# A change to a kernel

A Trainium2 kernel in raw Bass. Each change is traced through the code before it is run; then its result is given, and at the end why.

## The inputs

From the reference program:

~~~python
D_MODEL = 2048
BATCH = 1
SEQ = 1024
DEPTH = 1
CHUNK = 64
Q_BLOCK = 128
N_MIXERS = 4
BRANCH = D_MODEL
EPS = 1e-6
NEG_INF = -1e30
DIFF_V_DIM = 256
DIFF_HEADS = BRANCH // DIFF_V_DIM
DIFF_QK_DIM = DIFF_V_DIM // 2
BAND_HEAD_DIM = 64
BAND_HEADS = BRANCH // BAND_HEAD_DIM
BAND_PAST_CHUNKS = 8
BAND_PAST = BAND_PAST_CHUNKS * CHUNK
BAND_LEN = BAND_PAST + CHUNK
REL_CLIP = 256
FOX_HEAD_DIM = 128
FOX_HEADS = BRANCH // FOX_HEAD_DIM
POOL_WINDOWS = (2, 4, 8, 16)
POOL_GROUP = BRANCH // len(POOL_WINDOWS)
kernel_name = "hybrid_interleaved_streaming_encoder"
_drawn_inputs = setup_inputs
def setup_inputs(seed: int = 0) -> dict:
    key = jax.random.key(seed)
    ks = jax.random.split(key, 24)
    f32 = jnp.float32
    def nrm(k, shape, scale):
        return jax.random.normal(k, shape, f32) * scale
    D, W = D_MODEL, BRANCH
    return {
        "x": nrm(ks[0], (BATCH, SEQ, D), 1.0),
        "c": nrm(ks[1], (BATCH, D), 1.0),
        "ada_w": nrm(ks[2], (DEPTH, D, 3 * D), 0.5 * D ** -0.5),
        "ada_b": nrm(ks[3], (DEPTH, 3 * D), 0.02),
        "norm_pre": 1.0 + nrm(ks[4], (DEPTH, D), 0.05),
        "norm_post": 1.0 + nrm(ks[5], (DEPTH, D), 0.05),
        "diff_w_in": nrm(ks[6], (D, 4 * W), D ** -0.5),
        "diff_w_out": nrm(ks[7], (W, D), W ** -0.5),
        "diff_lambda_q1": nrm(ks[8], (DIFF_QK_DIM,), 0.1),
        "diff_lambda_k1": nrm(ks[9], (DIFF_QK_DIM,), 0.1),
        "diff_lambda_q2": nrm(ks[10], (DIFF_QK_DIM,), 0.1),
        "diff_lambda_k2": nrm(ks[11], (DIFF_QK_DIM,), 0.1),
        "diff_subln": 1.0 + nrm(ks[12], (DIFF_V_DIM,), 0.05),
        "band_w_in": nrm(ks[13], (D, 4 * W), D ** -0.5),
        "band_w_out": nrm(ks[14], (W, D), W ** -0.5),
        "band_rel_bias": nrm(ks[15], (BAND_HEADS, 2 * REL_CLIP + 1), 0.5),
        "fox_w_in": nrm(ks[16], (D, 4 * W + FOX_HEADS), D ** -0.5),
        "fox_w_out": nrm(ks[17], (W, D), W ** -0.5),
        "fox_forget_bias": 2.0 + nrm(ks[18], (FOX_HEADS,), 0.5),
        "pool_w_in": nrm(ks[19], (D, 2 * W), D ** -0.5),
        "pool_w_out": nrm(ks[20], (W, D), W ** -0.5),
        "pool_group_w": nrm(ks[21], (len(POOL_WINDOWS), POOL_GROUP, POOL_GROUP), POOL_GROUP ** -0.5),
        "pool_scale": 1.0 + nrm(ks[22], (W,), 0.1),
    }
def setup_inputs(seed=0):
    import zlib
    import numpy as np
    out = dict(_drawn_inputs(seed))
    spreads = {}
    factors = {'norm_pre': 3.249,
     'norm_post': 3.669,
     'diff_lambda_q1': 6.293,
     'diff_lambda_k1': 8.0,
     'diff_lambda_q2': 6.444,
     'diff_lambda_k2': 5.28,
     'diff_subln': 4.149}
    for name, (base, spread) in spreads.items():
        noise = np.random.default_rng([zlib.crc32(name.encode()), seed]).standard_normal(out[name].shape)
        drawn = base * np.exp(spread * noise) if base else spread * noise
        out[name] = __import__('jax').numpy.asarray(drawn.astype(out[name].dtype))
    for name, factor in factors.items():
        out[name] = (out[name] * factor).astype(out[name].dtype)
    return out
~~~

## The kernel

This version passes the check below. Parts that the changes do not touch are left out, as marked.

~~~python
from contextlib import ExitStack
import concourse.bass as bass
from concourse import mybir
F32 = mybir.dt.float32
F32R = mybir.dt.float32r
ALU = mybir.AluOpType
ACT = mybir.ActivationFunctionType
AX = mybir.AxisListType
P = 128
EPS = 1e-6
LAMBDA_INIT = 0.8 - 0.6
MASKED = -1e30
CHUNK = 64
def build(nc, x, c, ada_w, ada_b, norm_pre, norm_post, w_in, w_out, lq1, lk1, lq2, lk2, subln, out):
    _, SEQ, D = x.shape
    VD = subln.shape[0]
    HEADS = D // VD
    KT = D // P
    TT = SEQ // P
    HALF = SEQ // 2
    HT = HALF // P
# ... lines 22 to 25 left out
    LH = HEADS - 1
    UK = 4
    UNITS = KT // UK
    KP = KT // 2
    KB = KP // 2
    PARTS_IN = 4
    GP = PARTS_IN * HEADS
    NP = 7
    NA = GP * NP
    NALL = 2 * NA
# ... lines 36 to 38 left out
    P1, P2, P6, P5, P7, P3, P4 = range(NP)
    C11, C12, C22, C21 = range(4)
    BLOCK = {P2: C11, P7: C22, P3: C12, P4: C21}
    ORDER = (C11, C22, C12, C21)
    AT = {P2: 0, P7: 1, P3: 2, P4: 3}
    PART = (2, 0, 1, 3)
    SPREAD = [(2, 1)] * 4 + [(3, 1)] * 4
    assert sum(map(sum, SPREAD)) == PARTS_IN * NP and len(SPREAD) == NB
# ... lines 47 to 52 left out
    assert PREP0 + 4 * PREP < NA - 14
    GC = HALF
    GROUPS = D // GC
    OUTS = 2 * GROUPS * KT
    REG = OUTS - KT
    END = [(G + 1) * KT - 1 for G in range(2 * GROUPS)]
    STREAM = list(range(REG - KT)) + [u for k in range(KT) for u in (REG - KT + k, REG + k)]
# ... lines 60 to 71 stand in the diff
        def sem(name):
            return ctx.enter_context(nc.semaphore(name))
        base = [nc.sbuf_base]
        def at(name, shape, dt, where=None):
            size = 4
            for n in shape[1:]:
                size *= n
            off = base[0] if where is None else where[0]
            off = (off + 31) // 32 * 32
            t = nc.alloc_sbuf_tensor_at(name, shape, dt, offset=off)
            (base if where is None else where)[0] = off + size
            return t
# ... lines 84 to 99 left out
        rsx = at("rsx", [P, TT], F32)
        yss = at("yss", [P, HT, GROUPS], F32)
# ... lines 102 to 109 stand in the diff
        e1 = at("e1", [P, 2, KB, HALF], F32R)
        x1 = at("x1", [P, KP, TT, P], F32, [x1_at[0]])
        x2 = at("x2", [P, KP, TT, P], F32, [x1_at[0]])
        junk_at = [base[0]]
        blk.append(at("blk4", [P, 2, KB, HALF], F32R))
# ... lines 115 to 117 left out
        assert base[0] == hT_at[0] + 2 * KT * SEQ * 4
        ring_at = [base[0]]
        ring = at("ring", [P, RING, 2, KB, P], F32R)
        s_at = [base[0]]
        sums = at("sums", [P, 4, KB, P], F32)
        cc_at = [base[0]]
        cc = at("cc", [P, CCR, HALF], F32)
        cc_low = at("cc_low", [P, CCR, HALF], F32R, [cc_at[0]])
        mod_row = at("mod_row", [P, AC], F32, [cc_at[0]])
        tA = at("tA", [P, 4, HALF], F32, [cc_at[0] + HALF * 4])
        z5_at = [base[0]]
        x2s = at("x2s", [P, TT, D // 2], F32, [base[0]])
        blk.append(at("blk5", [P, 2, KB, HALF], F32R))
        blk.append(at("blk6", [P, 2, KB, HALF], F32R))
        k_sb = at("k_sb", [P, 4, SEQ], F32R, z5_at)
        v_sb = at("v_sb", [P, TT, 2, VD], F32R, z5_at)
        assert z5_at[0] == base[0]
        slotA = blk
        slotB = [e0, e1] + blk[:5]
        z6 = base[0]
        a_at = [z6]
        ada = at("ada", [P, 4, 2, AC], F32, a_at)
        h32_at = [a_at[0]]
        acc = at("acc", [P, 2, 2, AC], F32, a_at)
        h32 = at("h32", [P, 2, SEQ], F32, h32_at)
# ... lines 143 to 148 stand in the diff
        aT_hi = at("aT_hi", [P, NB, P], F32R, prob_at)
        aT_lo = at("aT_lo", [P, NB, P], F32R, prob_at)
        ev_at = [z_at[0]]
        ev = at("ev", [P, 4, HALF], F32R, z_at)
        evf = at("evf", [P, 4, HALF], F32, ev_at)
        q_sb = at("q_sb", [P, 4, P], F32R, z_at)
        z_sb = at("z_sb", [P, 2, P], F32, z_at)
        o_sb = at("o_sb", [P, VD], F32, z_at)
        osq = at("osq", [P, VD], F32, z_at)
        ozf = at("ozf", [P, 2, P], F32, z_at)
        oz = at("oz", [P, 2, 2, P], F32R, z_at)
        nmax = at("nmax", [P, 2], F32, z_at)
        lsum = at("lsum", [P, 2], F32, z_at)
        rinv = at("rinv", [P, 2], F32, z_at)
        coef = at("coef", [P, 1], F32, z_at)
        oss = at("oss", [P, 1], F32, z_at)
# ... lines 165 to 175 stand in the diff
        w_raw = at("w_raw", [P, 4, UK, P], F32, s_at)
        ysq = at("ysq", [P, GC], F32, cc_at)
        wl_at = [cc_at[0]]
        y_sb = at("y_sb", [P, HT, D], F32, cc_at)
        x_sb = at("x_sb", [P, HT, D], F32, cc_at)
        wl_hi = at("wl_hi", [P, KT, GC], F32R, wl_at)
        wl_lo = at("wl_lo", [P, KT, GC], F32R, wl_at)
        for used in (base, a_at, b_at, z_at, cc_at, wl_at):
            assert used[0] <= nc.sbuf_usable_end, (used[0], nc.sbuf_usable_end)
        ps = ctx.enter_context(nc.psum_tensor("ps", [P, 8, HALF], F32))
        Y, OB, SC, VX = 2, 3, 4, 7
        def dram(name, shape):
            return nc.dram_tensor(name, shape, F32, kind="Internal").ap()
        d_dr = dram("d_dr", [GP, 4, P, HALF])
        h_dr = dram("h_dr", [NP, P, 2, KB, HALF])
        q_dr = dram("q_dr", [HEADS * 4, P, SEQ])
        k_dr = dram("k_dr", [HEADS * 4, P, SEQ])
        v_dr = dram("v_dr", [HEADS * SEQ, 2, VD])
        z_dr = dram("z_dr", [HEADS * 2, P, SEQ])
        oz_dr = dram("oz_dr", [2, KT, P, SEQ])
# ... lines 196 to 209 left out
        mod_sum_ok = sem("mod_sum_ok")
        xT_mm, h_ev, h_sum, h_hi = sem("xT_mm"), sem("h_ev"), sem("h_sum"), sem("h_hi")
# ... lines 212 to 217 stand in the diff
        prod, ev_a, ev_d = sem("prod"), sem("ev_a"), sem("ev_d")
        d_st = [sem(f"d_st{i}") for i in range(CCR)]
# ... lines 220 to 231 left out
        oz7_ok, y_moved = sem("oz7_ok"), sem("y_moved")
        oz_ld = [sem(f"oz_ld{i}") for i in range(2 * UNITS)]
        wo_in = [sem(f"wo_in{i}") for i in range(4)]
        wo_hi_ok, wo_split, wo_used = sem("wo_hi_ok"), sem("wo_split"), sem("wo_used")
        gpb_in, xh_in = sem("gpb_in"), sem("xh_in")
        last_done = sem("last_done")
        out_done, y_ok, yss_ok = sem("out_done"), sem("y_ok"), sem("yss_ok")
        yms_ok, yr1, yrs_ok, fin, out_st = sem("yms_ok"), sem("yr1"), sem("yrs_ok"), sem("fin"), sem("out_st")
# ... lines 240 to 243 left out
        def group_of(i):
            if i < GP:
                return i
            return PART[(i - GP) % PARTS_IN] * HEADS + (i - GP) // PARTS_IN
        def head_part(i):
            return (i - GP) // PARTS_IN, PART[(i - GP) % PARTS_IN]
# ... lines 250 to 298 left out
        def _(sp):
# ... lines 300 to 321 left out
            def load_raw(i):
                if i >= 2:
                    sp.wait_ge(w_ok, NP * (i - 2) + P4 + 1)
# ... lines 325 to 331 left out
            def load_partial(i, b):
                buf, old = buffer_of(i, b), before_in[i, b]
                if old[0] < GP:
# ... lines 335 to 340 left out
            def store(i, pi):
                h, part = head_part(i)
                b, o = BLOCK[pi], AT[pi]
                m, half = (0, 0, 1, 1)[b], (0, 1, 1, 0)[b]
                buf = buffer_of(i, b)
                tok = slice(half * HALF, (half + 1) * HALF)
                sp.wait_ge(*split_done(i, o))
                if part == 3:
                    sp.dma_start(z_dr[h * 2 + m, :, tok], cc[:, buf]).then_inc(stored[o], 32)
                    return
                for s, src in enumerate((ev[:, o], cc_low[:, buf])):
                    if part == 2:
                        dst = v_dr[h * SEQ + half * HALF:h * SEQ + (half + 1) * HALF].rearrange("(t p) s d -> p t s d", p=P)
                        sp.dma_start(dst[:, :, s, m * P:(m + 1) * P],
                                     src.rearrange("p (t d) -> p t d", t=HT).bitcast(F32)).then_inc(stored[o], 16)
                    else:
                        sp.dma_start((q_dr, k_dr)[part][h * 4 + m * 2 + s, :, tok], src.bitcast(F32)).then_inc(stored[o], 16)
            def load_qk(h, qb):
                a = h * NB + qb
                if qb == 0:
                    for e in range(4):
                        sp.wait_ge(stored[e], (h * 4 + 3) * 32)
                if a > 0:
                    sp.wait_ge(s_done, a * 2)
                else:
                    sp.wait_ge(prod, NA)
                tok = slice(qb * P, (qb + 1) * P)
                hd = slice(h * 4, h * 4 + 4)
                sp.dma_start(q_sb[:, :, :].bitcast(F32), q_dr[hd, :, tok].rearrange("s p n -> p s n")).then_inc(q_ld, 16)
                sp.dma_start(k_sb[:, :, tok].bitcast(F32), k_dr[hd, :, tok].rearrange("s p n -> p s n")).then_inc(k_ld, 16)
            def load_v(h, qb):
# ... lines 372 to 377 left out
                sp.dma_start(v_sb[:, qb].bitcast(F32),
                             v_dr[h * SEQ + qb * P:h * SEQ + (qb + 1) * P]).then_inc(v_ld[qb % 2], 16)
# ... lines 380 to 410 left out
            def store_blk(z):
                j, y = divmod(z, NP)
                sp.wait_ge(h_lo_p, z + 1)
# ... lines 414 to 426 stand in the diff
                    load_raw(i + 2)
                if n >= 2 and (n - 2) % NP in BLOCK:
# ... lines 429 to 434 left out
                    sp.wait_ge(gp_cp, 1)
                    sp.dma_start(gp_dr[:, :], gpT[0:KT, :]).then_inc(gp_st, 16)
# ... lines 437 to 445 stand in the diff
            def slot(n):
                i, pi = divmod(n, NP)
                if n < NA + 2:
                    store_partial((n - 2) // NP, (n - 2) % NP)
                if n == NA + 1:
                    load_partial(GP, C22)
                if n == NA + 2:
# ... lines 453 to 458 stand in the diff
                    if w >= NA and w % NP in BLOCK and w == n - 1 - lag(w):
                        store(*divmod(w, NP))
                for w in (n - 5, n - 4):
                    if w >= NA and w % NP in BLOCK and w == n - 3 - lag(w):
                        f, b = w // NP, BLOCK[w % NP]
                        nxt = {C11: (f + 1, C12), C12: (f + 1, C21), C22: (f + 1, C22), C21: (f + 2, C11)}[b]
                        assert before_in[nxt] == (f, b) if nxt[0] < 2 * GP else True
                        if nxt[0] < 2 * GP:
                            load_partial(*nxt)
            def load_wo(n):
                if n < OUTS:
# ... lines 470 to 474 left out
                    sp.dma_start(w_raw[:, n % 4],
                                 w_out[k * P:(k + 1) * P, g * GC:(g + 1) * GC].rearrange("p (a c) -> p a c", c=P),
                                 ).then_inc(wo_in[n % 4], 16)
# ... lines 478 to 492 stand in the diff
                if n == NA + 26:
                    load_qk(0, 0)
                slot(n)
            n = NA + PARTS_IN * NP
            for h in range(1, HEADS):
                for qb in range(NB):
                    a = (h - 1) * NB + qb
# ... lines 500 to 508 stand in the diff
                        if n == NALL - 3:
                            for j in range(4):
# ... lines 511 to 516 stand in the diff
            OZ_AT = {(0, 1): (2, 0), (0, 2): (2, 1), (1, 1): (3, 0), (1, 2): (3, 1)}
            u = 4
            for qb in range(NB):
                load_v(LH, qb)
                for i in range(3):
# ... lines 522 to 524 left out
                    if (qb, i) in OZ_AT:
                        load_oz_first(*OZ_AT[qb, i])
                    if i == 0:
                        if qb + 1 < NB:
                            load_qk(LH, qb + 1)
                        if qb == 0:
                            for pi in (P3, P4):
                                store(2 * GP - 1, pi)
                        if qb >= NB - UNITS:
                            sp.wait_ge(oz_st, LH * NB * 32)
                            load_oz(1, 0, qb - NB + UNITS)
                        if qb == 3:
                            sp.wait_ge(prod, NALL)
# ... lines 538 to 540 left out
                        if qb == 0:
                            store_oz(LH - 1, NB - 1)
                        load_z(LH, qb)
# ... lines 544 to 551 stand in the diff
                r = (half * HT + t) * P
                if half:
                    for e in range(PARTS):
# ... lines 555 to 561 stand in the diff
            moved = u - 4
            last0 = END[GROUPS - 1]
            n = u
            for u in range(moved, REG):
                for _ in range(2 if u + 4 >= REG - KT else 1):
                    load_wo(n)
                    n += 1
# ... lines 569 to 575 stand in the diff
                    else:
                        load_x(0, e - UNITS)
# ... lines 578 to 587 left out
            sp.wait_ge(out_st, (HT + HT * PARTS) * 16)
        @block.gpsimd
        def _(pool):
# ... lines 591 to 600 left out
            for t in range(TT):
                col = slice(t, t + 1)
# ... lines 603 to 608 left out
            def add_w(i, which):
# ... lines 610 to 617 left out
                one, two = ((a21, a22), (sums[:, 0], a11), (a11, a21), (sums[:, 1], a12))[which]
                TTP(sums[:, which], one, two, ALU.add).then_inc(s_ok, 1)
# ... lines 620 to 638 left out
            def slot(n):
                i, pi = divmod(n, NP)
                if n - 1 >= NA and (n - 1) % NP in BLOCK:
                    f, fp = divmod(n - 1, NP)
                    h, part = head_part(f)
                    if part == 1:
# ... lines 645 to 647 left out
                        TTP(cc_low[:, buf], cc[:, buf], ev[:, o].bitcast(F32), ALU.subtract).then_inc(post_p, 1)
# ... lines 649 to 679 left out
        def _(act):
# ... lines 681 to 686 left out
            def high_w(m):
# ... lines 688 to 695 left out
                if m >= RING:
                    act.wait_ge(prod, m - RING + 1)
# ... lines 698 to 712 left out
            def modulate(y):
                js, q = divmod(y, 4)
                k, half = 2 * js + q // 2, q % 2
# ... lines 716 to 727 left out
            for j in range(4):
# ... lines 729 to 733 left out
                def high_h(y):
# ... lines 735 to 740 left out
                    A(slotA[(P1, P2, P3, P5, P7, P6, P4)[y]][:, 0, j], src, ACT.Copy).then_inc(h_hi, 1)
# ... lines 742 to 749 left out
            def first_out(n):
# ... lines 751 to 753 left out
                act.wait_ge(prod, n + 1)
                if uses[i, b] > 1:
                    act.wait_ge(d_st[buf], 16 * (uses[i, b] - 1))
                A(cc[:, buf], ps[:, bank_of(i, pi)], ACT.Copy, scale=-1.0 if pi == P4 else 1.0).then_inc(ev_a, 1)
# ... lines 758 to 778 left out
            def post_high(n):
# ... lines 780 to 782 left out
                if i > GP:
                    act.wait_ge(stored[o], 32 * (i - GP))
                src = cc[:, buffer_of(i, b)]
                if part == 2:
                    act.wait_ge(vt_mm, 4 * h + o + 1)
                    A(ev[:, o], ps[:, VX], ACT.Copy).then_inc(post_hi, 1)
                else:
                    act.wait_ge(*read_out(i, pi))
                    if part == 3:
                        A(evf[:, o], src, ACT.Tanh, scale=0.5).then_inc(post_hi, 1)
                    else:
                        A(ev[:, o], src, ACT.Copy, scale=QKSCALE if part == 0 else 1.0).then_inc(post_hi, 1)
            def slot_w(n):
                if n == NA:
                    first_out(NA - 1)
                if n + LOOK < NALL:
                    high_w(n + LOOK)
            def posts(n):
                for w in (n - 2, n - 1):
                    if w >= NA and w % NP in BLOCK and w == n - lag(w):
# ... lines 803 to 809 left out
                  bias=nmax[:, m:m + 1], accum_out=lsum[:, m:m + 1]).then_inc(exp_done, 1)
            def oz_high(h, qb):
# ... lines 812 to 818 stand in the diff
                        act.wait_ge(oz_st, a * 32)
                A(dst, ozf[:, :, :], ACT.Copy).then_inc(oz_hi_ok, 1)
            def aT_high(h, qb):
                for half, (b, e) in enumerate(halves(qb)):
                    act.wait_ge(t_done, turned(h * NB + qb, half))
                    A(aT_hi[:, b:e], ps[:, SC + half].rearrange("p (n c) -> p n c", c=P)[:, 0:e - b],
# ... lines 825 to 834 left out
            def split_next(u):
                n = u + 1
                if n < REG:
                    act.wait_ge(wo_in[POS[n] % 4], (POS[n] // 4 + 1) * 16)
                    if n < 2:
                        act.wait_ge(prod, NALL - 1)
# ... lines 841 to 843 left out
                if REG - KT <= n < REG:
# ... lines 845 to 848 left out
                    A(wl_hi[:, m - REG].rearrange("p (a c) -> p a c", c=P), w_raw[:, POS[m] % 4],
                      ACT.Copy).then_inc(wo_hi_ok, 1)
            for n in range(NA, NA + PARTS_IN * NP):
# ... lines 852 to 875 left out
            def y_square(G, t):
# ... lines 877 to 881 left out
                A(ysq[:, :], ps[:, OUT_BANK[t]], ACT.Square, accum_out=yss[:, t, G % GROUPS:G % GROUPS + 1]).then_inc(yss_ok, 1)
# ... lines 883 to 922 left out
        def _(dve):
            V = nc.vector
            TTV, STT = V.tensor_tensor, V.scalar_tensor_tensor
            dve.wait_ge(c_e, 1)
            V.tensor_scalar(cexp[:, :], cexp[:, :], 1.0, None, ALU.add).then_inc(c_ok, 1)
            dve.wait_ge(c_ok, 1)
            V.reciprocal(cexp[:, :], cexp[:, :]).then_inc(c_ok, 1)
            dve.wait_ge(c_ok, 2)
            TTV(cact[:, :], craw[:, :], cexp[:, :], ALU.mult).then_inc(c_ok, 1)
            dve.wait_ge(cols_t, 1)
            V.tensor_copy(cols[:, 0:R_LAM + 4], ps[:, OB, 0:R_LAM + 4]).then_inc(cols_ok, 1)
            dve.wait_ge(cols_ok, 1)
            TTV(lamp[:, 0:1], cols[:, R_LAM:R_LAM + 1], cols[:, R_LAM + 1:R_LAM + 2], ALU.mult).then_inc(lam_p, 1)
            TTV(lamp[:, 1:2], cols[:, R_LAM + 2:R_LAM + 3], cols[:, R_LAM + 3:R_LAM + 4], ALU.mult).then_inc(lam_p, 1)
            V.tensor_scalar(sub8[:, :], cols[:, R_SUB:R_SUB + 2], (1.0 - LAMBDA_INIT) / 2, None, ALU.mult).then_inc(cols_ok, 1)
            dve.wait_ge(lam_e, 1)
            TTV(lam[:, 2:3], lam[:, 1:2], lam[:, 0:1], ALU.subtract).then_inc(lam_ok, 1)
            dve.wait_ge(lam_ok, 1)
            V.tensor_scalar(lam[:, 3:4], lam[:, 2:3], -LAMBDA_INIT, None, ALU.add).then_inc(lam_ok, 1)
            def low_w(m):
# ... lines 943 to 947 left out
                TTV(ring[:, slot_, 1], src, ring[:, slot_, 0].bitcast(F32), ALU.subtract).then_inc(w_ok, 1)
# ... lines 949 to 964 left out
            for t in range(TT):
                dve.wait_ge(x_rs, t + 1)
                V.tensor_scalar(x1[:, :, t, :], x1[:, :, t, :], rsx[:, t:t + 1], None, ALU.mult).then_inc(x_sc, 1)
            for ch in range(4):
# ... lines 969 to 973 left out
                TTV(mod[:, k:k + 2], ps[:, SC, 0:2], cols[:, R_B + k:R_B + k + 2], ALU.add).then_inc(mod_sum_ok, 1)
# ... lines 975 to 979 left out
                def low_h(y):
# ... lines 981 to 983 left out
                    dst = slotA[(P1, P2, P3, P5, P7, P6, P4)[y]]
                    TTV(dst[:, 1, ch], src, dst[:, 0, ch].bitcast(F32), ALU.subtract).then_inc(h_lo_d, 1)
# ... lines 986 to 996 left out
            def first_out(n):
# ... lines 998 to 1000 left out
                dve.wait_ge(prod, n + 1)
                dve.wait_ge(ev_a, 4 * i + {P2: 1, P3: 2, P7: 3}[pi])
                if pi == P7:
                    STT(buf, bank, -1.0, buf, ALU.mult, ALU.subtract).then_inc(ev_d, 1)
                else:
                    TTV(buf, bank, buf, ALU.add).then_inc(ev_d, 1)
            def ada_row(w):
# ... lines 1008 to 1015 left out
                dst, src = acc[:, ch % 2, g % 2], ada[:, s % 4, w % 2]
# ... lines 1017 to 1022 left out
            def mod_cols(w):
                dve.wait_ge(mod_mm, w + 1)
                if w < 4:
                    k = 2 * (4 + w)
                    TTV(mod[:, k:k + 2], ps[:, OB, 0:2], cols[:, R_B + k:R_B + k + 2], ALU.add).then_inc(mod_sum_ok, 1)
# ... lines 1028 to 1032 left out
                else:
                    k = 2 * KT + 4 * (w - 4)
                    TTV(mod[:, k:k + 4], ps[:, OB, 0:4], cols[:, R_B + k:R_B + k + 4], ALU.add).then_inc(mod_ok, 1)
# ... lines 1036 to 1039 left out
            for n in range(NA):
# ... lines 1041 to 1049 left out
                if n == ADA0 + 16 * MODS + 6:
                    dve.wait_ge(gp_mm, 1)
                    V.tensor_copy(gpT[0:KT, :], ps[0:KT, OB, 0:P]).then_inc(gp_cp, 1)
                if 0 <= n - SCALE0 < TT:
# ... lines 1054 to 1056 left out
                    V.tensor_scalar(x2[:, :, t, :], x2[:, :, t, :], rsx[:, t:t + 1], None, ALU.mult).then_inc(x_sc, 1)
# ... lines 1058 to 1060 left out
            def take(n):
# ... lines 1062 to 1064 left out
                dve.wait_ge(prod, n + 1)
                if pi in (P1, P6, P5, P4):
                    dve.wait_ge(d_ld[buffer_of(i, b)], 16 * loads[i, b])
                else:
                    dve.wait_ge(ev_d, 3 * GP + NP * (i - GP) + {P2: P1, P7: P5, P3: P6}[pi] + 1)
# ... lines 1070 to 1096 left out
            def posts(n):
                for w in (n - 2, n - 1):
                    if w >= NA and w % NP in BLOCK and w == n - lag(w):
                        post_low(w)
            def maxes(h, qb, m):
# ... lines 1102 to 1105 left out
                V.memset(ps[0:CHUNK, bank + qb // HT, qb % HT * P + CHUNK:(qb % HT + 1) * P], MASKED).then_inc(masked, 1)
                dve.wait_ge(masked, a * 2 + m + 1)
                V.tensor_reduce(out=nmax[:, m:m + 1], in_=ps[:, bank:bank + 2].rearrange("p b n -> p (b n)")[:, 0:n],
                                axis=AX.X, op=ALU.max, negate=True).then_inc(max_done, 1)
            def out_scale(h, qb):
# ... lines 1111 to 1114 left out
                V.tensor_scalar(o_sb[:, :], ps[:, OB, 0:VD], ofac[:, 0:1], None, ALU.mult).then_inc(o_ok, 1)
            def gate(h, qb):
# ... lines 1117 to 1121 left out
                for m in range(2):
                    i = STT(ozf[:, m], ps[:, OB, VD + m * P:VD + (m + 1) * P], sub8[:, m:m + 1],
                            z_sb[:, m], ALU.mult, ALU.mult)
                i.then_inc(ozf_ok, 1)
            def oz_low(h, qb):
# ... lines 1127 to 1134 stand in the diff
            def combine(h, qb):
                a = h * NB + qb
                n = (qb + 1) * P
                dve.wait_ge(exp_done, a * 2 + 2)
                V.reciprocal(rinv[:, :], lsum[:, :]).then_inc(rinv_ok, 1)
# ... lines 1140 to 1144 left out
            def aT_low(h, qb):
                for half, (b, e) in enumerate(halves(qb)):
                    dve.wait_ge(at_hi_ok, turned(h * NB + qb, half))
                    TTV(aT_lo[:, b:e], ps[:, SC + half].rearrange("p (n c) -> p n c", c=P)[:, 0:e - b],
# ... lines 1149 to 1151 left out
            for n in range(NA, NA + PARTS_IN * NP):
# ... lines 1153 to 1155 left out
            n = NA + PARTS_IN * NP
# ... lines 1157 to 1183 left out
            def y_scale(G, t):
                half, g = G // GROUPS, G % GROUPS
# ... lines 1186 to 1198 stand in the diff
                dve.wait_ge(yss_ok, G * HT + tiles.stop)
                V.tensor_reduce(out=yms[:, tiles], in_=yss[:, tiles, :], axis=AX.X, op=ALU.add).then_inc(yms_ok, 1)
            def finish(half, t):
# ... lines 1202 to 1213 stand in the diff
                    STT(r, y, yrs[:, t:t + 1], r, ALU.mult, ALU.add).then_inc(fin, 1)
            def split_next(u):
                n = u + 1
                if n < REG:
                    dve.wait_ge(wo_hi_ok, POS[n] + 1)
                    TTV(w_lo[:, n % 2], w_raw[:, POS[n] % 4], w_hi[:, n % 2].bitcast(F32),
                        ALU.subtract).then_inc(wo_split, 1)
                if REG - KT <= n < REG:
                    m = n + KT
                    dve.wait_ge(wo_hi_ok, POS[m] + 1)
                    if m == REG:
                        dve.wait_ge(out_st, HT * 16)
                    TTV(wl_lo[:, m - REG].rearrange("p (a c) -> p a c", c=P), w_raw[:, POS[m] % 4],
                        wl_hi[:, m - REG].rearrange("p (a c) -> p a c", c=P).bitcast(F32),
                        ALU.subtract).then_inc(wo_split, 1)
            def tiles_done(u):
# ... lines 1230 to 1232 left out
                if u == END[GROUPS - 1] + 1:
                    y_rms(GROUPS - 1, slice(0, HT))
# ... lines 1235 to 1237 left out
            for qb in range(NB):
                n0, n1, n2 = SLOTS[qb]
                last = (LH, qb - 1) if qb else (LH - 1, NB - 1)
# ... lines 1241 to 1246 left out
                out_scale(*last)
# ... lines 1248 to 1253 left out
                gate(*last)
                combine(LH, qb)
                oz_low(*last)
# ... lines 1257 to 1271 left out
            gate(LH, NB - 1)
            oz_low(LH, NB - 1)
# ... lines 1274 to 1283 stand in the diff
                y_scale(2 * GROUPS - 1, t)
                finish(1, t)
        @block.tensor
        def _(pe):
            MM, TR = nc.tensor.matmul, nc.tensor.transpose
# ... lines 1289 to 1293 left out
            def x_turn(y):
                js, q = divmod(y, 4)
                k, half = 2 * (js % 4) + q // 2, q % 2
# ... lines 1297 to 1309 left out
                for t in range(HT):
                    i = TR(ps[:, X_BANK[q] if js < 4 else VX, t * P:(t + 1) * P], src[:, k, half * HT + t], ident[:, :])
# ... lines 1312 to 1327 left out
            def three(dst, a_hi, a_lo, b_hi, b_lo, start, stop):
                MM(dst, a_hi, b_hi, start=start, stop=False, skip_group_check=True)
                MM(dst, a_hi, b_lo, start=False, stop=False, skip_group_check=True)
                return MM(dst, a_lo, b_hi, start=False, stop=stop, skip_group_check=True)
            def begin(j):
                for pi in EARLY_PRODUCTS:
# ... lines 1334 to 1336 left out
                    three(ps[:, bank_of(0, pi)], ring[:, pi, 0, j], ring[:, pi, 1, j],
# ... lines 1338 to 1349 left out
            def product(n):
                i, pi = divmod(n, NP)
                pe.wait_ge(w_ok, n + 1)
                if pi == P1 and i >= 2:
                    pe.wait_ge(*read_out(i - 2, P4))
                elif pi == P2 and i:
                    pe.wait_ge(*read_out(i - 1, P3))
                elif pi == P6:
                    pe.wait_ge(*read_out(i, P1))
                elif pi == P5:
                    pe.wait_ge(*read_out(i, P2))
# ... lines 1361 to 1364 left out
                elif pi == P4:
                    pe.wait_ge(*read_out(i, P7))
                if n == NP:
                    pe.wait_ge(*read_out(0, P3))
                if i == 0:
# ... lines 1370 to 1376 stand in the diff
                                 at_[:, 0, j], at_[:, 1, j], first and j == 0, j == KB - 1)
                last.then_inc(prod, 1)
            for n in range(NA):
# ... lines 1380 to 1393 left out
            def slot(n):
                if n - 2 >= NA and (n - 2) % NP in BLOCK:
# ... lines 1396 to 1401 left out
            def v_turn(i, pi):
# ... lines 1403 to 1407 left out
                for t in range(HT):
                    last = TR(ps[:, VX, t * P:(t + 1) * P], cc[:, buffer_of(i, b), t * P:(t + 1) * P], ident[:, :])
                last.then_inc(vt_mm, 1)
            def scores(h, qb, m):
# ... lines 1412 to 1423 left out
                for b in range(0, n, HALF):
                    e = min(b + HALF, n)
                    dst = ps[:, bank + b // HALF, 0:e - b]
                    last = three(dst, q_sb[:, 2 * m], q_sb[:, 2 * m + 1], k_sb[:, 2 * m, b:e], k_sb[:, 2 * m + 1, b:e], True, True)
                last.then_inc(s_done, 1)
            def turn(h, qb):
                a = h * NB + qb
                pe.wait_ge(comb_done, a + 1)
                for b in range(qb + 1):
                    last = TR(ps[:, SC + b // HT, (b % HT) * P:(b % HT + 1) * P], prob[:, 0, b * P:(b + 1) * P], ident[:, :])
                    if b == qb or b == HT - 1:
                        last.then_inc(t_done, 1)
            def weighted(h, qb):
# ... lines 1437 to 1440 left out
                for b in range(qb + 1):
                    if b % HT == 0:
                        pe.wait_ge(at_done, turned(a, b // HT))
                    last = three(ps[:, OB, 0:VD], aT_hi[:, b], aT_lo[:, b], v_sb[:, b, 0], v_sb[:, b, 1], b == 0, b == qb)
                last.then_inc(pv_done, 1)
            def o_turn(h, qb):
                a = h * NB + qb
                pe.wait_ge(o_ok, a + 1)
                for m in range(2):
                    last = TR(ps[:, OB, VD + m * P:VD + (m + 1) * P], o_sb[:, m * P:(m + 1) * P], ident[:, :])
                last.then_inc(oT_done, 1)
            def before(a):
                return divmod(a - 1, NB)
            for n in range(NA, NA + PARTS_IN * NP):
                slot(n)
            n = NA + PARTS_IN * NP
# ... lines 1457 to 1472 left out
            def tick(u):
                G, k = divmod(u, KT)
                half = G // GROUPS
                if G % GROUPS == 0 and k % UK == 0:
                    pe.wait_ge(oz_ld[half * UNITS + k // UK], 2 * 16)
                if G % GROUPS == 0 and k == KT - 2:
                    pe.wait_ge(oz7_ok, (half + 1) * HT)
                pe.wait_ge(wo_split, POS[u] + 1)
                b_hi = w_hi[:, u % 2].rearrange("p a c -> p (a c)")
                b_lo = w_lo[:, u % 2].rearrange("p a c -> p (a c)")
                for t in range(HT):
                    if u == 0:
                        if t == 0:
                            pe.wait_ge(ev_d, 3 * GP + NP * GP)
# ... lines 1487 to 1493 stand in the diff
            u = 0
            for qb in range(NB):
# ... lines 1496 to 1513 left out
            for t in range(HT):
                pe.wait_ge(y_ok, (2 * GROUPS - 2) * HT + t + 1)
                tok = slice((HT + t) * P, (HT + t + 1) * P)
# ... lines 1517 to 1523 stand in the diff
def kernel(**inputs):
    import numpy as _np
# ... lines 1526 to 1538 left out
~~~

## The check

Each version is built for the chip and then run in the instruction-level simulator with its race detector on. The run must end, and the outputs must be finite and agree with the reference within bounds. A version can fail by a data race, a semaphore race, a deadlock, NaN or inf, wrong values, a read of memory that it has not written, or a refusal by the build. The simulator fills memory that was never written with NaN and refuses most reads of bytes that still belong to an earlier tile.

## Change 1, to the kernel above

~~~diff
--- before.py
+++ after.py
@@ -60,12 +60,13 @@
     POS = {u: n for n, u in enumerate(STREAM)}
     SLOTS = [(1, 1, 1), (1, 1, 1), (1, 1, 1), (1, 1, 1), (1, 1, 2), (2, 2, 2), (2, 2, 2), (2, 2, 2)]
     assert sum(map(sum, SLOTS[:HT])) + SLOTS[HT][0] < KT - 2
-    PARTS = 4
+    PARTS = UNITS
     EARLY = 2
     OUT_BANK = (0, 1, 2, 7)
     X_BANK = (3, 5, 6, 7)
     EARLY_PRODUCTS = (0, 1, 3)
     ADA_RING = 6
+    assert GC == UK * P
     assert END[EARLY] >= sum(map(sum, SLOTS)) > END[EARLY - 1]
     ctx = ExitStack()
     with ctx:
@@ -102,8 +103,6 @@
         yms = at("yms", [P, HT], F32)
         yrs = at("yrs", [P, HT], F32)
         hT_at = [(base[0] + 31) // 32 * 32]
-        tail_at = [hT_at[0]]
-        late_at = [hT_at[0]]
         blk = [at(f"blk{i}", [P, 2, KB, HALF], F32R) for i in range(4)]
         x1_at = [base[0]]
         e0 = at("e0", [P, 2, KB, HALF], F32R)
@@ -143,6 +142,7 @@
         b_at = [z6]
         tB = at("tB", [P, 4, HALF], F32, b_at)
         stg = at("stg", [P, 2, 2, HALF], F32R, b_at)
+        e2 = at("e2", [P, 2, KB, HALF], F32R, [z6])
         z_at = [z6]
         prob_at = [z6]
         prob = at("prob", [P, 2, SEQ], F32, z_at)
@@ -165,11 +165,12 @@
         oms = at("oms", [P, 1], F32, z_at)
         orr = at("orr", [P, 1], F32, z_at)
         ofac = at("ofac", [P, 1], F32, z_at)
-        hT_hi = at("hT_hi", [P, KT, SEQ], F32R, tail_at)
-        yx_at = [tail_at[0]]
-        hT_lo = at("hT_lo", [P, KT, SEQ], F32R, tail_at)
-        yx = at("yx", [P, KT, SEQ], F32, yx_at)
-        x_late = at("x_late", [P, KT, SEQ], F32, late_at)
+        PLACES = ((4, 5), (0, 1), (2, 3), (6, 7))
+        place = [[hT_at[0] + q * UK * SEQ * 4 for q in two] for two in PLACES]
+        hT_hi = [at(f"hT_hi{j}", [P, UK, SEQ], F32R, [place[j][0]]) for j in range(UNITS)]
+        hT_lo = [at(f"hT_lo{j}", [P, UK, SEQ], F32R, [place[j][1]]) for j in range(UNITS)]
+        yx = [at(f"yx{j}", [P, UK, SEQ], F32, [place[j][1]]) for j in range(UNITS)]
+        x_late = [at(f"x_late{j}", [P, UK, SEQ], F32, [place[j][0]]) for j in range(UNITS)]
         w_hi = at("w_hi", [P, 2, UK, P], F32R, ring_at)
         w_lo = at("w_lo", [P, 2, UK, P], F32R, ring_at)
         gpb = at("gpb", [P, D], F32, ring_at)
@@ -212,6 +213,7 @@
         h_lo_p, h_lo_d = sem("h_lo_p"), sem("h_lo_d")
         stg_st = [sem("stg_st0"), sem("stg_st1")]
         blk_in = [sem(f"blk_in{i}") for i in range(NP)]
+        blk_late = sem("blk_late")
         gp_ok, gp_mm, gp_cp, gp_st = sem("gp_ok"), sem("gp_mm"), sem("gp_cp"), sem("gp_st")
         raw_in = [sem("raw_in0"), sem("raw_in1")]
         s_ok, w_hi_ok, w_ok = sem("s_ok"), sem("w_hi_ok"), sem("w_ok")
@@ -414,13 +416,14 @@
                 op = (P1, P2, P3, P5, P7, P6, P4)[y]
                 sp.dma_start(h_dr[op, :, :, j], stg[:, z % 2].bitcast(F32)).then_inc(stg_st[z % 2], 16)
             def load_blk(op):
-                if op < 2:
+                if op in (P1, P2, P4):
                     for e in range(2):
                         sp.wait_ge(stg_st[e], 16 * 14)
                     sp.wait_ge(xT_mm, 32)
                 else:
                     sp.wait_ge(prod, NA - NP + op - 1)
-                sp.dma_start(slotB[op][:, :, :, :].bitcast(F32), h_dr[op]).then_inc(blk_in[op], 16)
+                dst = e2 if op == P4 else slotB[op]
+                sp.dma_start(dst[:, :, :, :].bitcast(F32), h_dr[op]).then_inc(blk_in[op], 16)
             for n in range(NA):
                 i, pi = divmod(n, NP)
                 if pi == P3:
@@ -437,9 +440,9 @@
                 j, r = divmod(n - PREP0 - 5, PREP)
                 if 0 <= j < 4 and r < NP:
                     store_blk(j * NP + r)
-                if n in (NA - 22, NA - 20):
-                    load_blk((n - NA + 22) // 2)
-                if n > NA - 6:
+                if n in (NA - 22, NA - 20, NA - 18):
+                    load_blk((P1, P2, P4)[(n - NA + 22) // 2])
+                if NA - 6 < n < NA - 1:
                     load_blk(n - NA + 7)
                 if NA - 3 <= n < NA - 1:
                     load_partial(GP, (C11, C12)[n - NA + 3])
@@ -453,6 +456,9 @@
                     load_partial(GP, C21)
                 if n == NA + 3:
                     load_partial(GP + 1, C11)
+                if n == NA + 10:
+                    sp.wait_ge(prod, NA - 2)
+                    sp.dma_start(slotB[P4][:, :, :, :].bitcast(F32), h_dr[P4]).then_inc(blk_late, 16)
                 if pi == P3 and i + 2 < 2 * GP:
                     load_raw(i + 2)
                 for w in (n - 3, n - 2):
@@ -478,15 +484,15 @@
             def load_oz(half, s, j):
                 tok = slice(half * HALF, (half + 1) * HALF)
                 kts = slice(j * UK, min((j + 1) * UK, KT - 2))
-                sp.dma_start((hT_hi, hT_lo)[s][:, kts, tok].bitcast(F32),
+                sp.dma_start((hT_hi, hT_lo)[s][j][:, 0:kts.stop - kts.start, tok].bitcast(F32),
                              oz_dr[s, kts, :, tok].rearrange("k p n -> p k n")).then_inc(oz_ld[half * UNITS + j], 16)
             def load_oz_first(j, s):
                 if (j, s) == (UNITS - 1, 1):
                     sp.wait_ge(w_ok, NALL)
                 else:
-                    at_product = {(0, 1): 0, (1, 1): 1, (0, 0): 2, (1, 0): 3, (2, 0): 4, (3, 0): 5, (2, 1): 6}[j, s]
+                    at_product = 2 * j + s
                     sp.wait_ge(prod, NALL - NP + at_product + 1)
-                if (j, s) == (0, 1):
+                if (j, s) == (0, 0):
                     sp.wait_ge(oz_st, ((LH - 1) * NB + HT) * 32)
                 load_oz(0, s, j)
             for n in range(NA, NA + PARTS_IN * NP):
@@ -500,9 +506,8 @@
                     load_v(h - 1, qb)
                     load_qk(*divmod(a + 1, NB))
                     if a + 1 == LH * NB:
+                        load_oz_first(0, 0)
                         load_oz_first(0, 1)
-                        load_oz_first(1, 1)
-                        load_oz_first(0, 0)
                     for _ in range(sum(SPREAD[qb])):
                         slot(n)
                         n += 1
@@ -511,6 +516,7 @@
                                 load_wo(j)
                     if a + 1 == LH * NB:
                         load_oz_first(1, 0)
+                        load_oz_first(1, 1)
                     load_z(h - 1, qb)
                     if a:
                         store_oz(*before(a))
@@ -544,8 +550,9 @@
             def load_x(half, t):
                 r = (half * HT + t) * P
                 if half:
-                    sp.dma_start(x_late[:, :, t * P:(t + 1) * P],
-                                 x[0, r:r + P, :].rearrange("p (k c) -> p k c", c=P)).then_inc(xh_in, 16)
+                    for j in range(UNITS):
+                        sp.dma_start(x_late[j][:, :, t * P:(t + 1) * P],
+                                     x[0, r:r + P, j * GC:(j + 1) * GC].rearrange("p (k c) -> p k c", c=P)).then_inc(xh_in, 16)
                 else:
                     sp.dma_start(x_sb[:, t], x[0, r:r + P, :]).then_inc(xh_in, 16)
             def store_out(half, t):
@@ -555,7 +562,7 @@
                         sp.wait_ge(fin, HT + t * PARTS + e + 1)
                         kts = slice(e * KT // PARTS, (e + 1) * KT // PARTS)
                         sp.dma_start(out[0, r:r + P, kts.start * P:kts.stop * P].rearrange("p (k c) -> p k c", c=P),
-                                     x_late[:, kts, t * P:(t + 1) * P]).then_inc(out_st, 16)
+                                     x_late[e][:, :, t * P:(t + 1) * P]).then_inc(out_st, 16)
                 else:
                     sp.wait_ge(fin, t + 1)
                     sp.dma_start(out[0, r:r + P, :], x_sb[:, t]).then_inc(out_st, 16)
@@ -569,7 +576,7 @@
                 e = (u - moved - 3 - HT) // 2
                 if (u - moved - 3 - HT) % 2 == 0 and 0 <= e < UNITS + HT:
                     if e == 0:
-                        sp.wait_ge(y_moved, HT)
+                        sp.wait_ge(y_moved, EARLY * HT)
                         sp.wait_ge(oz7_ok, NB)
                     if e < UNITS:
                         load_oz(1, 1, e)
@@ -812,7 +819,7 @@
                 a = h * NB + qb
                 act.wait_ge(ozf_ok, a + 1)
                 if h == LH:
-                    dst = hT_hi[:, KT - 2:KT, qb * P:(qb + 1) * P]
+                    dst = hT_hi[UNITS - 1][:, UK - 2:UK, qb * P:(qb + 1) * P]
                 else:
                     dst = oz[:, 0]
                     if a:
@@ -1127,8 +1134,8 @@
                 a = h * NB + qb
                 dve.wait_ge(oz_hi_ok, a + 1)
                 if h == LH:
-                    kts, tok = slice(KT - 2, KT), slice(qb * P, (qb + 1) * P)
-                    TTV(hT_lo[:, kts, tok], ozf[:, :, :], hT_hi[:, kts, tok].bitcast(F32),
+                    kts, tok = slice(UK - 2, UK), slice(qb * P, (qb + 1) * P)
+                    TTV(hT_lo[UNITS - 1][:, kts, tok], ozf[:, :, :], hT_hi[UNITS - 1][:, kts, tok].bitcast(F32),
                         ALU.subtract).then_inc(oz7_ok, 1)
                 else:
                     TTV(oz[:, 1], ozf[:, :, :], oz[:, 0].bitcast(F32), ALU.subtract).then_inc(oz_ok, 1)
@@ -1186,13 +1193,13 @@
                 if G == 0 and t == 0:
                     dve.wait_ge(gpb_in, 16)
                 dve.wait_ge(yss_ok, G * HT + t + 1)
-                kts, tok = slice(g * GC // P, (g + 1) * GC // P), slice(t * P, (t + 1) * P)
+                tok = slice(t * P, (t + 1) * P)
                 if G < EARLY:
-                    dst = yx[:, kts, HALF + t * P:HALF + (t + 1) * P]
+                    dst = yx[g][:, :, HALF + t * P:HALF + (t + 1) * P]
                 elif half == 0:
                     dst = y_sb[:, t, g * GC:(g + 1) * GC].rearrange("p (k c) -> p k c", c=P)
                 else:
-                    dst = yx[:, kts, tok]
+                    dst = yx[g][:, :, tok]
                 TTV(dst, ps[:, OUT_BANK[t]].rearrange("p (k c) -> p k c", c=P),
                     gpb[:, g * GC:(g + 1) * GC].rearrange("p (k c) -> p k c", c=P), ALU.mult).then_inc(y_ok, 1)
             def y_rms(G, tiles):
@@ -1202,12 +1209,11 @@
                 dve.wait_ge(yrs_ok, 1 + half * (t + 1))
                 dve.wait_ge(y_ok, (half + 1) * GROUPS * HT - (HT - 1 - t if half else 0))
                 if t == 0:
-                    dve.wait_ge(xh_in, (half + 1) * HT * 16)
+                    dve.wait_ge(xh_in, (HT + half * HT * UNITS) * 16)
                 if half:
                     tok = slice(t * P, (t + 1) * P)
                     for e in range(PARTS):
-                        kts = slice(e * KT // PARTS, (e + 1) * KT // PARTS)
-                        y, r = yx[:, kts, tok], x_late[:, kts, tok]
+                        y, r = yx[e][:, :, tok], x_late[e][:, :, tok]
                         STT(r, y, yrs[:, t:t + 1], r, ALU.mult, ALU.add).then_inc(fin, 1)
                 else:
                     y, r = y_sb[:, t], x_sb[:, t]
@@ -1274,10 +1280,11 @@
             for v in range(u + 2, REG):
                 split_next(v)
                 if v < u + 2 + HT:
-                    t, n = v - u - 2, EARLY * GC // P
+                    t = v - u - 2
                     dve.wait_ge(y_ok, EARLY * HT)
-                    V.tensor_copy(y_sb[:, t, 0:n * P].rearrange("p (k c) -> p k c", c=P),
-                                  yx[:, 0:n, HALF + t * P:HALF + (t + 1) * P]).then_inc(y_moved, 1)
+                    for g in range(EARLY):
+                        V.tensor_copy(y_sb[:, t, g * GC:(g + 1) * GC].rearrange("p (k c) -> p k c", c=P),
+                                      yx[g][:, :, HALF + t * P:HALF + (t + 1) * P]).then_inc(y_moved, 1)
                 tiles_done(v)
             for t in range(HT):
                 y_rms(2 * GROUPS - 1, slice(t, t + 1))
@@ -1370,7 +1377,11 @@
                     pe.wait_ge(h_lo_d, 3 * NP + start_low(pi))
                 if i == GP:
                     pe.wait_ge(blk_in[pi], 16)
+                if i == GP + PARTS_IN and pi == P4:
+                    pe.wait_ge(blk_late, 16)
                 at_ = (slotA if i < GP else slotB)[pi]
+                if GP <= i < GP + PARTS_IN and pi == P4:
+                    at_ = e2
                 first = pi in (P1, P2, P5)
                 for j in range(KB - 1 if n in EARLY_PRODUCTS else 0, KB):
                     last = three(ps[:, bank_of(i, pi)], ring[:, n % RING, 0, j], ring[:, n % RING, 1, j],
@@ -1487,7 +1498,7 @@
                     elif k == 0:
                         pe.wait_ge(y_ok, (G - 1) * HT + t + 1)
                     tok = slice((half * HT + t) * P, (half * HT + t + 1) * P)
-                    last = three(ps[:, OUT_BANK[t]], hT_hi[:, k, tok], hT_lo[:, k, tok], b_hi, b_lo, k == 0, k == KT - 1)
+                    last = three(ps[:, OUT_BANK[t]], hT_hi[k // UK][:, k % UK, tok], hT_lo[k // UK][:, k % UK, tok], b_hi, b_lo, k == 0, k == KT - 1)
                     if k == KT - 1 and t < HT - 1:
                         last.then_inc(out_done, 1)
                 last.then_inc(wo_used, 1)
@@ -1517,7 +1528,7 @@
                 for k in range(KT):
                     if t == 0:
                         pe.wait_ge(wo_split, POS[REG + k] + 1)
-                    last = three(ps[:, OUT_BANK[t]], hT_hi[:, k, tok], hT_lo[:, k, tok], wl_hi[:, k], wl_lo[:, k], k == 0, k == KT - 1)
+                    last = three(ps[:, OUT_BANK[t]], hT_hi[k // UK][:, k % UK, tok], hT_lo[k // UK][:, k % UK, tok], wl_hi[:, k], wl_lo[:, k], k == 0, k == KT - 1)
                 last.then_inc(last_done, 1)
 _INS = ["x", "c", "ada_w", "ada_b", "norm_pre", "norm_post", "diff_w_in", "diff_w_out", "diff_lambda_q1",
         "diff_lambda_k1", "diff_lambda_q2", "diff_lambda_k2", "diff_subln"]
~~~

### Trace

1. Hunks in order.
 - `PARTS = UNITS`, `assert GC == UK * P`: constants only.
 - `tail_at`, `late_at` removed.
 - `e2` added: [P,2,KB,HALF] F32R at z6.
 - `hT_hi`, `hT_lo`, `yx`, `x_late` each become four pieces at `PLACES`.
 - Semaphore `blk_late` added.
 - `load_blk`: P4 joins the early group and goes to `e2`. Calls move to NA-22, NA-20, NA-18 and NA-5..NA-2.
 - NA+10: second load of P4 into `slotB[P4]`, on `blk_late`.
 - `load_oz`, `load_oz_first`: piece indices, thresholds `2 * j + s`; the issue places of (0,0), (0,1), (1,1) change.
 - `load_x`, `store_out`: per piece; `xh_in` counts change.
 - `y_moved` wait becomes EARLY*HT.
 - `oz_high`, `oz_low`, `y_scale`, `finish`, the move copies and the output matmuls: piece indices.
 - `product`: waits on `blk_late`, and reads `e2` for P4 while i is in GP..GP+3.

2. Constants. D=2048 and SEQ=1024 give KT=16, TT=8, HALF=512, HT=4, UNITS=4, KB=4, GP=32, NP=7, NA=224, NALL=448, GC=512, GROUPS=4, REG=112. GC equals UK*P = 512, so the new assert holds. PARTS stays 4.

3. Do the pieces tile the old region? One piece is 4*1024*4 = 16384 bytes, and a `blk` is 2*4*512*4 = 16384. From `hT_at`: blk0..3 are slots 0..3, e0 is 4, e1 is 5, blk4 is 6. The passing assert puts the end at 131072, eight slots. The pieces (hi,lo) are (4,5), (0,1), (2,3), (6,7), each slot once. No growth.

4. Are the first output loads late enough? The order is P1=0, P2=1, P6=2, P5=3, P7=4, P3=5, P4=6, and `slotB = [e0, e1] + blk[:5]`.
 - (0,0) goes to slot 4 = e0, read by P1, and waits product 0.
 - (0,1) is e1, product 1. (1,0) is blk0, product 2. (1,1) is blk1, product 3.
 - (2,0) is blk2, product 4. (2,1) is blk3, product 5. (3,0) is blk4, product 6, so `prod` >= 448.
 - (3,1) is slot 7, still under `w_ok` NALL; its address has not moved.
 Each threshold matches its reader. (0,0) and (0,1) are issued before the last four slots and need only `prod` 442 and 443, no later than the removed order needed (444). The `oz_st` wait moved to (0,0), now the first issued.

5. Does ACT's `hT_hi[UNITS - 1][:, UK - 2:UK, ...]` overwrite blk4 while the last P4 reads it? `oz_high` waits `ozf_ok`, which comes from `gate` on `ps[:, OB, VD...]`, written by `o_turn` on TensorE. That transpose is issued after product NALL-1, and the Trainium skill's TensorE page says MATMULs start and complete in program order. Closed for rows 14 and 15.

6. Early results. `yx[g]` for g=0,1 takes the second-half columns of slots 5 and 1. The copies go `for g in range(EARLY)` over four tiles, making 8 increments, and SP waits `EARLY * HT` = 8 before `load_oz(1, 1, e)` overwrites those columns. `finish(0, t)` reads `y_sb` behind `xh_in` >= 64, whose loads SP issues after that wait. Closed.

7. Late x. `load_x(1, t)` makes four DMAs of 16, so the total is 64 + 4*4*16 = 320, and the new wait is (4 + 16)*16 = 320. `store_out` part e uses `x_late[e]`, 4*128 columns, matching kts. The start of the late loads stands in lines left out; the columns (first half of the hi pieces) keep the old need that every half-0 tick be done.

8. The matmul indices `[k // UK][:, k % UK, tok]` agree with `load_oz` (`0:kts.stop - kts.start`, 4 rows, or 2 for j=3) and with rows 2 and 3 from `oz_high` and `oz_low`. Closed.

9. `blk_late`: at NA+10 SP waits `prod` >= NA-2. blk4 is `slotA[P7]`, last read by product NA-3, so it is free. The first reader is i=GP+4, n=NA+34, waiting `blk_late` 16. Closed.

10. Which bytes does `e2` hold, and who else uses them between NA-18 and the last P4 read at NA+27? `e2` is z6+0 to z6+16384. `tB` takes 8192 and `stg` 8192 from z6; the `stg_st` waits of 16*14 cover the `stg` stores. The end of the `ada` reads stands in left-out lines.
 Next comes the z list. `z_at = [z6]`; `prob` is 2*1024*4 = 8192, z6+0 to z6+8192. Then `ev = at("ev", [P, 4, HALF], F32R, z_at)`, 4*512*4 = 8192, z6+8192 to z6+16384. `evf` has the same bytes. `q_sb` starts at z6+16384, outside.
 So `prob` shares only the hi half of `e2`, and `ev` coincides with the whole lo half: `ev[:, o]` is exactly `e2[:, 1, o]`.

11. Is `ev` idle until the attention phase, as `prob` may be? No. ACT's `posts(n)` runs for w >= NA. The first block is w = NA+1 (P2 of i=GP, o = AT[P2] = 0). `head_part(GP)` gives part PART[0] = 2, so `post_high` does `act.wait_ge(vt_mm, 4 * h + o + 1)` and then `A(ev[:, o], ps[:, VX], ACT.Copy)`. With h=0 the wait is `vt_mm` >= 1. The guard `if i > GP` waits only on old stores. The posts are for n-1 or n-2, so this falls at about NA+2 or NA+3, before product NA+6.

12. Does anything order that write with the DMA into `e2`? The DMA is issued at NA-18 and signals only `blk_in[P4]`. The printed wait on it is TensorE's `if i == GP: pe.wait_ge(blk_in[pi], 16)` at pi=P4, product NA+6. The transpose behind `vt_mm` = 1 is a turn of product NA+1's block, called from PE's `slot` for `n - 2 >= NA`, around NA+3. That is before TensorE meets `blk_in[P4]`. So on the printed lines no wait on `blk_in[P4]` stands between the DMA write and the ACT write of `ev[:, 0]`.

13. Do the reads fare better? Product NA+6 reads `e2[:, 1, j]` for j=0..3. ACT's posts of P7 (NA+4, o=1), P3 (NA+5, o=2) and P4 (NA+6, o=3) write `ev[:, 1..3]` around and after it; for P7 there is no wait on `prod` for the `e2` reader, and the guard is again the turn. Over GP..GP+3 `ev` is rewritten with q, k or v parts (`evf` for z). Even in a serial order, `e2[:, 1, 0]` holds the v high part when P4 reads it, so the low terms of the product would be wrong. TensorE's read of j=1 against the P7 post of the same group is an unordered pair unless left-out lines add a wait.

14. Weighing. The pieces, thresholds and counts of steps 3 to 9 close. The fault is `e2` at z6, whose lo half is the live `ev` buffer for n >= NA. It is certain by address. First met is likely the pair of the DMA into `e2` and ACT's write of `ev`, then the product read against ACT's posts. Wrong values would follow if every pair happened to be ordered, but the race is reported before outputs are compared. The forecast is a data race.

Verdict before the run: it fails with a data race (chance of passing: 4 in 100).

### Result

The version read memory that it had not written, or went out of bounds.

~~~text
RuntimeError: Attempt to read data for sbuf tensor e2_97 (id: 54) accessed memory that's potentially conflicting with
  - ev_101 (line 82, 
~~~

## Trying a fix

Steps 10 to 13 found it: the message's `e2_97` is product P4's operand and `ev_101` the posts' buffer; the message is cut there. A repair must give `ev` bytes outside `e2`; later-used z tiles can share, if `q_sb`'s first load waits for `e2`'s last read.

~~~diff
--- before.py
+++ after.py
@@ -149,7 +149,4 @@
         aT_hi = at("aT_hi", [P, NB, P], F32R, prob_at)
         aT_lo = at("aT_lo", [P, NB, P], F32R, prob_at)
-        ev_at = [z_at[0]]
-        ev = at("ev", [P, 4, HALF], F32R, z_at)
-        evf = at("evf", [P, 4, HALF], F32, ev_at)
         q_sb = at("q_sb", [P, 4, P], F32R, z_at)
         z_sb = at("z_sb", [P, 2, P], F32, z_at)
@@ -158,4 +155,7 @@
         ozf = at("ozf", [P, 2, P], F32, z_at)
         oz = at("oz", [P, 2, 2, P], F32R, z_at)
+        ev_at = [z_at[0]]
+        ev = at("ev", [P, 4, HALF], F32R, z_at)
+        evf = at("evf", [P, 4, HALF], F32, ev_at)
         nmax = at("nmax", [P, 2], F32, z_at)
         lsum = at("lsum", [P, 2], F32, z_at)
@@ -366,5 +366,5 @@
                     sp.wait_ge(s_done, a * 2)
                 else:
-                    sp.wait_ge(prod, NA)
+                    sp.wait_ge(prod, NA + PARTS_IN * NP)
                 tok = slice(qb * P, (qb + 1) * P)
                 hd = slice(h * 4, h * 4 + 4)
~~~

`q_sb` to `oz` take 8192 bytes, so `ev` starts at z6+16384, where `e2` ends, and the total stays the same. The first `load_qk` now waits for product NA+27, the last reader of `e2`; that product likely needs no later SP slot. The new risk is `ev` over `acc` and `h32`, but their last uses likely precede `blk_in[P1]`, hence `vt_mm`. A pass is likely. Chance of passing: 83 in 100.

The patched version passed the check.

The run confirms that the new offsets and the later `load_qk` leave no read that the check refuses; it did not test the move of `ev` or the later wait alone, and the patched version was not run on a chip. The patch cures the fault. It gives up the earlier first `load_qk`, whose `k_sb` load now waits too, though of the two tiles that it loads only `q_sb` shares bytes with `e2`. Placing `ev` over `acc` and `h32` rested on left-out lines, as the forecast allowed.

## Why change 1 failed

The rule is the check's: it refuses most reads of bytes that a later tile's write has taken over, even where waits order the two. Before the change, P4 of these groups read blk4, outside the z list, so the posts could write `ev` freely. A chip would be harmed too: by the code, product NA+6, reading after the post of NA+1, takes v's high part for the low half of its operand at j=0. Not run.

The trace in hindsight. Steps 10 and 11 reached the shared bytes and the writer. One error is in step 14. Step 13 is right that in a serial order "the low terms of the product would be wrong", but step 14 drew from it "Wrong values would follow if every pair happened to be ordered". That assumed that an ordered overwrite is seen only in the outputs. `e2` and `ev` are two tiles, so a P4 product that reads `e2` after the post fails at its read, even where waits order the two.

Step 14 also took for granted that the DMA and ACT pair of step 12 would be reported first. The post of NA+1 comes before the read at NA+6 by waits: ahead of product NA+6, TensorE's turn of P7's block waits for `post_d`, which is raised behind that post, so the read meets bytes that `ev` has taken over. The run reported no race.

The patched version has neither pair of steps 12 and 13, since `ev` no longer touches `e2`.

To carry over. When a new buffer is laid by hand over an existing list, add up the list's offsets and find every tile on the same bytes that is written between the new buffer's load and its last read. If waits order the overwrite between the new buffer's load and its read, expect the checker to refuse most such reads under the new name, before any outputs are compared.
